# Transformer trunk with latent and neighborhood attention, expert-choice MoE, gated embedding

A Trainium2 kernel in Tile, and a series of changes to it. Each change is traced through the code, then its result is given.

The kernel keeps the residual `x` of 512 tokens by 1024 channels in SBUF and runs `L` layers over it: two attention branches, a routed expert stage with 16 experts of 64 slots, and a tanh-gated addition of `pw`. TensorE does projections, gathers and scatters by one-hot matmuls, with operands split into a rounded part and a remainder for three-term products in `mm3`; VectorE and ScalarE evacuate PSUM, and GpSimd does some SBUF-only elementwise work. Experts 0 to 3 are finished one at a time by `down`, while the hidden values of experts 4 to 15 are kept in `gTs` and multiplied by `moe_w2` in four column blocks `q` over six expert pairs. Large buffers rotate through 15 slots of tag "s8", small statistics through six slots per tag of `small`, and PSUM through eight one-bank slots in four pools. Dependencies between tiles, and the reuse of their slots, order the engines.

## The kernel

This version passes the check below. Parts that the changes do not touch are left out, as marked.

~~~python
from contextlib import ExitStack
import ml_dtypes
import numpy as np
import concourse.bass as bass
import concourse.tile as tile
from concourse import mybir
from concourse._compat import with_exitstack
F32 = mybir.dt.float32
F32R = mybir.dt.float32r
I32 = mybir.dt.int32
BF16 = mybir.dt.bfloat16
AF = mybir.ActivationFunctionType
ALU = mybir.AluOpType
AX = mybir.AxisListType
PSUM = bass.MemoryType.PSUM
P = 128
D = 1024
S = 512
NE = 16
CAP = 64
NEARLY = 5
ONE = 4
NA_ = 6
RING = 15
EARLY_END = ONE * 12 - 4
GATHER_B = 8
BLOCKED = 4
PLE_AT = 13
SPL = 3
GATED = (3, 6)
GW, GH = 64, 8
EPS = 1e-6
WIN = ((0, 192), (64, 256), (192, 256), (320, 192))
MARGIN = (0, 64, 64, 64)
NCH = (2, 3, 3, 2)
FIRST = (0, 0, 1, 2)
BOFF = (0, 192, 192, 448)
SLOT = {(0, 0): 0, (0, 1): 1, (1, 0): 2, (1, 1): 3, (1, 2): 4, (2, 1): 5, (2, 2): 6, (2, 3): 7, (3, 2): 8, (3, 3): 9}
@with_exitstack
def trunk(ctx, tc, a, out, L=2, dbg=None):
    nc = tc.nc
    ve, sc, gp, pe = nc.vector, nc.scalar, nc.gpsimd, nc.tensor
    dma = nc.sync.dma_start
    const = ctx.enter_context(tc.tile_pool(name="const", bufs=1))
    small = ctx.enter_context(tc.tile_pool(name="small", bufs=6))
    s8 = ctx.enter_context(tc.tile_pool(name="s8", bufs=15))
    psA = ctx.enter_context(tc.tile_pool(name="psA", bufs=3, space=PSUM))
    psS = ctx.enter_context(tc.tile_pool(name="psS", bufs=2, space=PSUM))
    psT = ctx.enter_context(tc.tile_pool(name="psT", bufs=2, space=PSUM))
    psO = ctx.enter_context(tc.tile_pool(name="psO", bufs=1, space=PSUM))
    def slot(dt=F32, shape=(P, 4, S)):
        return s8.tile(list(shape), dt, tag="s8", name="s8")
    x = const.tile([P, 4, D], F32, name="x")
    def load_x(c):
        dma(x[:, c, :], a["x"][c * P:(c + 1) * P, :])
    load_x(0)
    def load(name):
        t = const.tile(list(a[name].shape), F32, name=name)
        dma(t, a[name])
        return t
    ident = load("ident")
    def acopy(o, i, scale=1.0):
        sc.activation(o, i, AF.Copy, scale=scale)
    def bc(ap, n):
        return ap.unsqueeze(2).to_broadcast([P, ap.shape[1], n])
    def rstd_of(ss, n, width):
        v = small.tile([P, n], F32, tag="rs_v", name="rs_v")
        ve.tensor_scalar(v, ss, 1.0 / width, EPS, ALU.mult, ALU.add)
        y = small.tile([P, n], F32, tag="rs_y", name="rs_y")
        t = small.tile([P, n], F32, tag="rs_t", name="rs_t")
        yi = y.bitcast(I32)
        ve.tensor_scalar(yi, v.bitcast(I32), 1, None, ALU.arith_shift_right)
        ve.tensor_scalar(yi, yi, -1, 0x5F3759DF, ALU.mult, ALU.add)
        h = small.tile([P, n], F32, tag="rs_h", name="rs_h")
        ve.tensor_scalar(h, v, -0.5, None, ALU.mult)
        for _ in range(3):
            if n == 1:
                ve.scalar_tensor_tensor(t, y, y, h, ALU.mult, ALU.mult)
            else:
                ve.tensor_tensor(t, y, y, ALU.mult)
                ve.tensor_tensor(t, t, h, ALU.mult)
            ve.scalar_tensor_tensor(y, t, 1.5, y, ALU.add, ALU.mult)
        return y
    def split(ps, h, lo):
        acopy(h, ps)
        ve.tensor_sub(lo, ps, h.bitcast(F32))
    def mm3(ps, pairs):
        n = 3 * len(pairs)
        i = 0
        for (sh, sl), (mh, ml) in pairs:
            for s_, m_ in ((sh, mh), (sh, ml), (sl, mh)):
                pe.matmul(ps, s_, m_, start=(i == 0), stop=(i == n - 1))
                i += 1
    first = True
    for l in range(L):
        w_in = a["w_in"][l]
        wst = ExitStack()
        wp = wst.enter_context(tc.tile_pool(name=f"w{l}", bufs=3, reuse_waits="tile"))
        def load_w(src, kc, n):
            raw = wp.tile([P, kc, n], F32, tag="raw", bufs=2, name="raw")
            d = dma(raw, src.rearrange("(k p) n -> p k n", p=P))
            wh = wp.tile([P, kc, n], F32R, tag="wh", name="wh")
            wl = wp.tile([P, kc, n], F32R, tag="wl", name="wl")
            acopy(wh, raw)
            ve.tensor_sub(wl, raw, wh.bitcast(F32))
            return wh, wl, d
        hh = [slot(F32R) for _ in range(2)]
        hl = [slot(F32R) for _ in range(2)]
        hT_h = [hh[k // 4][:, k % 4, :] for k in range(8)]
        hT_l = [hl[k // 4][:, k % 4, :] for k in range(8)]
        with tc.tile_pool(name=f"n{l}", bufs=2, side="right", reuse_waits="tile") as np_:
            grow = np_.tile([P, D], F32, bufs=1, name="grow")
            dma(grow, a["g_mix"][l])
            for c in range(4):
                if first and c:
                    load_x(c)
                ss = small.tile([P, 1], F32, tag="ss", name="ss")
                xn = np_.tile([P, D], F32, tag="xn", name="xn")
                sc.activation(xn, x[:, c, :], AF.Square, accum_out=ss)
                r = rstd_of(ss, 1, D)
                ve.scalar_tensor_tensor(xn, x[:, c, :], r, grow, ALU.mult, ALU.mult)
                cs_ = slice(c * P, (c + 1) * P)
                for q in range(2):
                    ps = psT.tile([P, 4, P], F32, tag="T", name="tp")
                    for k in range(4):
                        pe.transpose(ps[:, k, :], xn[:, (4 * q + k) * P:(4 * q + k + 1) * P], ident)
                    split(ps, hh[q][:, :, cs_], hl[q][:, :, cs_])
        if first:
            first = False
            gains, lgains, tk, iota, wr = (load(n) for n in ("gains", "lgains", "tk", "iota", "w_router"))
        def w_cols(c0, n):
            return [load_w(w_in[i * 512:(i + 1) * 512, c0:c0 + n], 4, n) for i in range(2)]
        def tok_proj(c0, n, sink):
            w = w_cols(c0, n)
            for cc in range(2):
                ps = psA.tile([P, 2, 256], F32, tag="A", name="tokp")
                for j in range(2):
                    c = 2 * cc + j
                    mm3(ps[:, j, :n], [((hT_h[k][:, c * P:(c + 1) * P], hT_l[k][:, c * P:(c + 1) * P]),
                                        (w[k // 4][0][:, k % 4, :], w[k // 4][1][:, k % 4, :])) for k in range(8)])
                sink(2 * cc, ps)
        def t_proj(c0, sink):
            w = w_cols(c0, 256)
            for j in range(2):
                ps = psA.tile([P, S], F32, tag="A", name="tp_")
                mm3(ps, [((w[k // 4][0][:, k % 4, j * P:(j + 1) * P], w[k // 4][1][:, k % 4, j * P:(j + 1) * P]),
                          (hT_h[k], hT_l[k])) for k in range(8)])
                sink(j, ps)
        lt = ExitStack()
        lp = lt.enter_context(tc.tile_pool(name=f"lat{l}", bufs=1, side="right", reuse_waits="tile"))
        lat = lp.tile([P, 4, 704], F32, name="lat")
        tq = lp.tile([P, 2, S], F32, name="tq")
# ... lines 153 to 159 left out
            def halves(j):
                for i in range(2):
                    yield 2 * j + i, slice(64 * i, 64 * i + 64), slice(64 - 64 * i, 128 - 64 * i)
            def sink_q(j, ps):
                for i, r, o in halves(j):
                    acopy(q4[r, i, :], ps[r, :], 0.125)
                    ve.scalar_tensor_tensor(q4[o, i, :], ps[r, :], 0.125, q4[r, i, :].bitcast(F32), ALU.mult, ALU.subtract)
            def sink_k(j, ps):
                for i, r, o in halves(j):
                    acopy(k4[r, i, :], ps[r, :])
                    acopy(k4[o, i, :], ps[r, :])
                    ve.tensor_sub(kl[r, j, :], ps[r, :], k4[r, i, :].bitcast(F32))
# ... lines 172 to 174 left out
        ss = small.tile([P, 8], F32, tag="ss8", name="ss8")
        for c in range(4):
            junk = lp.tile([P, 384], F32, tag="junk", bufs=2, name="junk")
            sc.activation(junk, lat[:, c, 0:384], AF.Square, accum_out=ss[:, c:c + 1])
            junk = lp.tile([P, 384], F32, tag="junk", bufs=2, name="junk")
# ... lines 180 to 182 left out
        latn = lp.tile([P, 4, 640], F32, name="latn")
        kr = lp.tile([P, 4, 4, 32], F32, name="kr")
        t0 = lp.tile([P, 4, 32], F32, name="t0")
        t1 = lp.tile([P, 4, 32], F32, name="t1")
# ... lines 187 to 196 left out
        for k in range(5):
            ps = psT.tile([P, S], F32, tag="T", name="tp")
# ... lines 199 to 203 left out
        krT = psT.tile([P, S], F32, tag="T", name="krT")
# ... lines 205 to 209 left out
        for g in range(4):
            w = load_w(a["wq_up"][l][:, g * 256:(g + 1) * 256], 3, 256)
            for j in range(2):
                ps = psA.tile([P, S], F32, tag="A", name="qup")
# ... lines 214 to 220 left out
        for g in range(2):
            w = load_w(a["wkv_up"][l][:, g * 256:(g + 1) * 256], 2, 256)
            for j in range(2):
                ps = psA.tile([P, S], F32, tag="A", name="kup")
# ... lines 225 to 229 left out
        for g in range(2):
            w = load_w(a["wkv_up"][l][:, 512 + g * 256:512 + (g + 1) * 256], 2, 256)
            for cc in range(2):
                ps = psA.tile([P, 2, 256], F32, tag="A", name="vup")
# ... lines 234 to 240 left out
        def put_y(o, yh, yl):
            acopy(yh, o)
            ve.tensor_sub(yl, o, yh.bitcast(F32))
        with tc.tile_pool(name=f"mla{l}", bufs=2, side="right", reuse_waits="tile") as ap_:
            for pr in range(4):
                for half in range(2):
                    pts = []
                    for hh_ in range(2):
                        h = 2 * pr + hh_
                        pt = ap_.tile([P, 4, 256], F32, tag="pt", bufs=4, name="pt")
                        for cc in range(2):
                            c = 2 * half + cc
                            s = psS.tile([P, S], F32, tag="S", name="s")
                            pe.matmul(s, qx[h // 4][:, h % 4, c * P:(c + 1) * P], kx[h // 4][:, h % 4, :], start=True, stop=True)
                            nm = small.tile([P, 1], F32, tag="nm", name="nm")
                            ve.tensor_reduce(nm, s, AX.X, ALU.max, negate=True)
                            sm = small.tile([P, 1], F32, tag="sm", name="sm")
                            pr_ = ap_.tile([P, S], F32, tag="p", bufs=4, name="p")
                            sc.activation(pr_, s, AF.Exp, bias=nm, accum_out=sm)
                            rs = small.tile([P, 1], F32, tag="rs", name="rs")
                            ve.reciprocal(rs, sm)
                            gp.tensor_scalar(pr_, pr_, rs, 1.0, ALU.mult, ALU.mult)
                            tp = psT.tile([P, 4, P], F32, tag="T", name="tp")
# ... lines 264 to 267 left out
                    o = psO.tile([P, 256], F32, tag="O", name="o")
# ... lines 269 to 282 left out
        mp = mt.enter_context(tc.tile_pool(name=f"m{l}", bufs=3, side="right", reuse_waits="tile"))
        with tc.tile_pool(name=f"na{l}", bufs=2, side="right", reuse_waits="tile") as ap_:
            pad = [ap_.tile([P, NCH[c] * P], F32, tag=f"pad{c}", bufs=1, name=f"pad{c}") for c in range(4)]
            for b in pad:
                gp.memset(b, 0.0)
            for pr in range(4):
                pts = []
                for hh_ in range(2):
                    h = 2 * pr + hh_
                    r = slice(hh_ * 64, hh_ * 64 + 64)
                    bias = ap_.tile([P, 640], F32, tag="bias", name="bias")
                    sc.dma_start(bias, a["bias"][l, h])
                    pt = ap_.tile([P, 10, P], F32, tag="pt", bufs=3, name="pt")
                    for c in range(4):
                        k0, kn = WIN[c]
                        s = psS.tile([P, 256], F32, tag="S", name="s")
# ... lines 299 to 302 left out
                        sb = ap_.tile([P, 256], F32, tag="sb", bufs=3, name="sb")
                        nm = small.tile([P, 1], F32, tag="nm", name="nm")
                        ve.tensor_tensor_reduce(out=sb[:, :kn], in0=s[:, :kn], in1=bias[:, BOFF[c]:BOFF[c] + kn], scale=-1.0,
                                                scalar=3.0e38, op0=ALU.add, op1=ALU.min, accum_out=nm)
                        sm = small.tile([P, 1], F32, tag="sm", name="sm")
                        sc.activation(sb[:, :kn], sb[:, :kn], AF.Exp, scale=-1.0, bias=nm, accum_out=sm)
                        rs = small.tile([P, 1], F32, tag="rs", name="rs")
# ... lines 310 to 313 left out
                        tp = psT.tile([P, 3, P], F32, tag="T", name="tp")
# ... lines 315 to 319 left out
                o = psO.tile([P, S], F32, tag="O", name="o")
# ... lines 321 to 332 left out
        for br, (g0, wo, yh, yl) in enumerate(((2240, a["w_mla_o"][l], yb_h, yb_l), (3264, a["w_na_o"][l], ya_h, ya_l))):
            for g in range(4):
                sg = []
                def gate(j, ps):
                    t = mp.tile([P, S], F32, tag="sg", name="sg")
                    sc.activation(t, ps, AF.Tanh, scale=0.5)
                    sg.append(t)
                t_proj(g0 + g * 256, gate)
                w = load_w(wo[:, g * 256:(g + 1) * 256], 4, 256)
                for j in range(2):
                    m = 2 * g + j
                    ps = psA.tile([P, S], F32, tag="A", name="op")
# ... lines 345 to 357 left out
        rp = rt.enter_context(tc.tile_pool(name=f"r{l}", bufs=1, side="right", reuse_waits="tile"))
        lg = psO.tile([P, 4, NE], F32, tag="O", name="lg")
        ss = small.tile([P, 4, 4], F32, tag="ss16", name="ss16")
        gates = []
        for g in range(4):
            w = [load_w(a["w_out"][l][i * 512:(i + 1) * 512, g * 256:(g + 1) * 256], 4, 256) for i in range(2)]
            gates.append(w[1][2])
            for cc in range(2):
                ps = psA.tile([P, 2, 256], F32, tag="A", name="xo")
# ... lines 367 to 372 left out
                for c in (2 * cc, 2 * cc + 1):
                    junk = rp.tile([P, 256], F32, tag="junk", bufs=2, name="junk")
                    sc.activation(junk, x[:, c, g * 256:(g + 1) * 256], AF.Square, accum_out=ss[:, c, g:g + 1])
            for k in (2 * g, 2 * g + 1):
                ps = psT.tile([P, S], F32, tag="T", name="tp")
                for c in range(4):
                    pe.transpose(ps[:, c * P:(c + 1) * P], x[:, c, k * P:(k + 1) * P], ident)
                t = rp.tile([P, S], F32, tag="h2", bufs=3, name="h2")
                if k % 2:
                    sc.activation(t, ps, AF.Identity, scale=gains[:, 1, l, k:k + 1])
                else:
                    ve.tensor_scalar(t, ps, gains[:, 1, l, k:k + 1], None, ALU.mult)
                for c in range(4):
                    pe.matmul(lg[:, c, :], t[:, c * P:(c + 1) * P], wr[:, l, k, :], start=(k == 0 and c == 0),
                              stop=(k == 7), skip_group_check=True)
        rt.close()
        wst.close()
        if dbg and l == 0:
            dma(dbg["x1"].rearrange("(c p) d -> p c d", p=P), x)
        et = ExitStack()
        ep = et.enter_context(tc.tile_pool(name=f"e{l}", bufs=2, reuse_waits="tile"))
        rt = ExitStack()
        rp = rt.enter_context(tc.tile_pool(name=f"g{l}", bufs=1, side="right", reuse_waits="tile"))
        kt = ExitStack()
        kp = kt.enter_context(tc.tile_pool(name=f"k{l}", bufs=1, side="right", reuse_waits="tile"))
        ft = ExitStack()
        fw = ft.enter_context(tc.tile_pool(name=f"f{l}", bufs=NEARLY, reuse_waits="tile"))
        nw = [0]
        def w_tile(src):
            i = nw[0]
            nw[0] += 1
            early = (i - 12) % (RING + NEARLY) < NEARLY and 12 <= i < EARLY_END
            gate_dma = gates[1 + (i >= GATED[0]) + (i >= GATED[1])]
            t = (fw if early else s8).tile([P, 2, D], F32, tag="w" if early else "s8", name="w")
            with tc.issue_after(gate_dma.ins):
                dma(t, src.rearrange("(k p) n -> p k n", p=P))
            return t
        before = kp.tile([P, 4, S], BF16, name="before")
        sc.dma_start(before, a["before"])
        s4_ = small.tile([P, 4], F32, tag="s4_", name="s4_")
        ve.tensor_reduce(s4_, ss, AX.X, ALU.add)
        rx = rstd_of(s4_, 4, D)
        lgs = ep.tile([P, 4, NE], F32, bufs=1, name="lgs")
        aff = ep.tile([P, 4, NE], F32, bufs=1, name="aff")
        pos = ep.tile([P, 4, NE], F32, bufs=1, name="pos")
        ve.tensor_tensor(lgs, lg, bc(rx, NE), ALU.mult)
        nm = small.tile([P, 4], F32, tag="nm4", name="nm4")
        ve.tensor_reduce(nm, lgs, AX.X, ALU.max, negate=True)
        ve.tensor_tensor(lgs, lgs, bc(nm, NE), ALU.add)
        sc.activation(lgs, lgs, AF.Exp)
        sm = small.tile([P, 4], F32, tag="sm4", name="sm4")
        ve.tensor_reduce(sm, lgs, AX.X, ALU.add)
        ve.reciprocal(sm, sm)
        ve.tensor_tensor(aff, lgs, bc(sm, NE), ALU.mult)
        rowp = psT.tile([P, S], F32, tag="T", name="rowp")
        for c in range(4):
            pe.matmul(rowp[:, c * P:(c + 1) * P], aff[:, c, 0:1].to_broadcast([P, P]), ident, start=(c == 0), stop=(c == 3), skip_group_check=True)
        junk = kp.tile([P, S], F32, tag="row", bufs=3, name="junk")
        rank = small.tile([P, 2, 4], F32, tag="ss16", name="rank")
        for c in range(4):
            ve.tensor_scalar(junk, rowp, aff[:, c, 0:1], 1.0, ALU.is_gt, ALU.add, accum_out=rank[:, 0, c:c + 1])
            ve.scalar_tensor_tensor(junk, rowp, aff[:, c, 0:1], before[:, c, :], ALU.is_equal, ALU.mult, accum_out=rank[:, 1, c:c + 1])
        pos0 = ep.tile([P, 4], F32, bufs=1, name="pos0")
        ve.tensor_tensor(pos0, rank[:, 0, :], rank[:, 1, :], ALU.add)
        g_moe = gains[:, 1, l, :]
        def gather_one(e):
            s0 = rp.tile([P, 4, CAP], F32, tag="s0", bufs=2, name="s0")
            for c in range(4):
                at = pos[:, c, e:e + 1] if e else pos0[:, c:c + 1]
                ve.tensor_scalar(s0[:, c, :], iota, at, rx[:, c:c + 1], ALU.is_equal, ALU.mult)
            xt = rp.tile([P, S], F32, tag="xt", name="xt")
            xg = rp.tile([P, 4, 2, CAP], F32, tag="xg0", bufs=2, name="xg0")
            g2 = g_moe.rearrange("p (h j) -> p j h", h=2)
            n = 1 if e else 2
            w = S // n
            for i in range(n):
                ps = psS.tile([P, w], F32, tag="S", name="gat")
                for c in range(4):
                    for hf in range(2):
                        pe.matmul(ps[hf * 64:(hf + 1) * 64, :], s0[:, c, :], x[:, c, hf * S + i * w:hf * S + (i + 1) * w],
                                  start=(c == 0), stop=(c == 3))
                xv = xt[:, i * w:(i + 1) * w]
                acopy(xv[:, 0:256], ps[:, 0:256])
                if w > 256:
                    ve.tensor_copy(xv[:, 256:], ps[:, 256:])
                m = w // P
                ps = psT.tile([P, m, 2, CAP], F32, tag="T", name="tp")
                for j in range(m):
                    pe.transpose(ps[:, j].rearrange("p a b -> p (a b)"), xv[:, j * P:(j + 1) * P], ident)
                ve.tensor_tensor(xg[:, m * i:m * i + m], ps, g2[:, m * i:m * i + m].unsqueeze(3).to_broadcast([P, m, 2, CAP]), ALU.mult)
            return lambda k: xg[:, k % 4, k // 4, :]
        xg = gather_one(0)
        aT = psT.tile([P, S], F32, tag="T", name="aT")
        for c in range(4):
            pe.transpose(aT[:NE, c * P:(c + 1) * P], aff[:, c, :], ident)
        def row():
            return kp.tile([NE, S], F32, tag="row", bufs=3, name="row")
        cur = row()
        ve.tensor_copy(cur.rearrange("e (r c) -> e r c", r=GH), aT[:NE, :].rearrange("e (c r) -> e r c", r=GH))
        for _ in range(CAP // 8):
            m8 = kp.tile([NE, 8], F32, tag="m8", bufs=2, name="m8")
            ve.max(m8, cur)
            nxt = row()
            ve.match_replace(nxt, m8, cur, -1.0)
            cur = nxt
        sel = row()
        ve.tensor_scalar(sel, cur, 0.0, None, ALU.is_lt)
        cs = row()
        ve.tensor_tensor_scan(cs, sel, sel, 0.0, ALU.add, ALU.max)
        ps1 = row()
        ve.tensor_tensor(ps1.rearrange("e (c r) -> e r c", r=GH), cs.rearrange("e (r c) -> e r c", r=GH),
                         sel.rearrange("e (r c) -> e r c", r=GH), ALU.mult)
        pT = psT.tile([P, 4, NE], F32, tag="T", name="pT")
        for c in range(4):
            pe.transpose(pT[:, c, :], ps1[:, c * P:(c + 1) * P], ident[:NE, :NE])
        ve.tensor_copy(pos, pT)
        ve.tensor_copy(pos[:, :, 0], pos0)
        if dbg and l == 0:
            dma(dbg["pos"], pos.rearrange("p c e -> p (c e)"))
            dma(dbg["aff"], aff.rearrange("p c e -> p (c e)"))
        kt.close()
        def where(pr):
            sv = qp.tile([P, 4, 2, CAP], F32, tag="oh", bufs=4, name="sv")
            for c in range(4):
                ve.tensor_tensor(sv[:, c], bc(pos[:, c, 2 * pr:2 * pr + 2], CAP), iota.unsqueeze(1).to_broadcast([P, 2, CAP]), ALU.is_equal)
            ps = psT.tile([P, S], F32, tag="T", name="tp")
            for c in range(4):
                pe.transpose(ps[:, c * P:(c + 1) * P], sv[:, c].rearrange("p a b -> p (a b)"), ident)
            svT = qp.tile([P, S], F32R, tag="svT", bufs=(NE - BLOCKED) // 2, name="svT")
            acopy(svT, ps)
            ps = psT.tile([P, 2], F32, tag="T", name="val")
            for c in range(4):
                pe.matmul(ps, sv[:, c].rearrange("p a b -> p (a b)"), aff[:, c, 2 * pr:2 * pr + 2], start=(c == 0), stop=(c == 3))
            val = small.tile([P, 1], F32, tag="ss", name="val")
            for ee in range(2):
                r = slice(ee * CAP, (ee + 1) * CAP)
                ve.tensor_scalar(val[r, :], ps[r, ee:ee + 1], 0.5, None, ALU.mult)
            return svT, val
        def gather(pool, e0, n):
            xg = pool.tile([P, 8, n * CAP], F32, tag="xg", bufs=1, name="xg")
            s = ga.tile([P, 4, n, CAP], F32R, tag="sel", bufs=1, name="sel")
            for c in range(4):
                ve.tensor_tensor(s[:, c], bc(pos[:, c, e0:e0 + n], CAP), iota.unsqueeze(1).to_broadcast([P, n, CAP]), ALU.is_equal)
            for k in range(8):
                xh = ga.tile([P, 4, P], F32R, tag="xh", name="xh")
                xl = ga.tile([P, 4, P], F32R, tag="xl", name="xl")
# ... lines 519 to 522 left out
                ps = psS.tile([P, n * CAP], F32, tag="S", name="gat")
# ... lines 524 to 531 left out
        def hidden(e, xg, new=None):
            t13 = []
            for wsrc in (a["moe_w1"], a["moe_w3"]):
                ps = psA.tile([P, S], F32, tag="A", name="t13")
# ... lines 536 to 542 left out
            u = ep.tile([P, S], F32, tag="u", bufs=1, name="u")
# ... lines 544 to 546 left out
            tp = psT.tile([P, 4, 2, CAP], F32, tag="T", name="gT")
            for q in range(4):
                pe.transpose(tp[:, q].rearrange("p a b -> p (a b)"), u[:, q * P:(q + 1) * P], ident)
            gT = new() if new else ep.tile([P, 4, 2, CAP], F32, tag="gT", name="gT")
            acopy(gT, tp)
            return gT
        def down(e, gT, ob):
            po = psA.tile([P, S], F32, tag="A", name="po")
            for k in range(8):
                if k % 2 == 0:
                    w = w_tile(a["moe_w2"][l, e][k * P:(k + 2) * P, :])
                for hf in range(2):
                    pe.matmul(po[hf * 64:(hf + 1) * 64, :], gT[:, k % 4, k // 4, :], w[:, k % 2, hf * S:(hf + 1) * S],
                              start=(k == 0), stop=(k == 7))
            r = slice(e % 2 * 64, e % 2 * 64 + 64)
            acopy(ob[r, 0:S], po[0:64, :])
            ve.tensor_copy(ob[r, S:D], po[64:128, :])
        def scatter(pr, ob):
            svT, val = where(pr)
            for hf in range(2):
                oh = qp.tile([P, S], F32R, tag="oh", bufs=4, name="oh")
                ol = qp.tile([P, S], F32R, tag="oh", bufs=4, name="ol")
# ... lines 569 to 571 left out
                for c in range(4):
                    ps = psS.tile([P, S], F32, tag="S", name="sca")
# ... lines 574 to 578 left out
        def outputs():
            t = s8.tile([P, 2, D], F32, tag="s8", name="ob")
            obs.extend((t[:, 0, :], t[:, 1, :]))
        for e in range(ONE):
# ... lines 583 to 588 left out
            else:
                ft.close()
                qt = ExitStack()
                qp = qt.enter_context(tc.tile_pool(name=f"q{l}", bufs=2, reuse_waits="tile"))
                gt = ExitStack()
                ga = gt.enter_context(tc.tile_pool(name=f"ga{l}", bufs=2, reuse_waits="tile"))
# ... lines 595 to 599 left out
        def load_s(src, k=4):
            raw, h = slot(), slot(F32R)
            lo = slot(F32R) if k == 4 else h[:, k:2 * k, :]
            dma(raw[:, 0:k, :], src.rearrange("(k p) n -> p k n", p=P))
            for i in range(0, k, 2):
                acopy(h[:, i:i + 2, :], raw[:, i:i + 2, :])
                ve.tensor_sub(lo[:, i:i + 2, :], raw[:, i:i + 2, :], h[:, i:i + 2, :].bitcast(F32))
            return h, lo
        room = []
        def kept():
            if not room:
                t = slot(F32, (P, 4, 4, 2, CAP))
                room.extend(t[:, i] for i in range(4))
            return room.pop(0)
        for e in range(ONE, NE):
            if e % 4 == 0 and e < BLOCKED:
                outputs()
            if e == GATHER_B:
                xgB = gather(xt_.enter_context(tc.tile_pool(name=f"x{l}", bufs=1, side="right", reuse_waits="tile")), ONE + NA_, NE - ONE - NA_)
            if e == ONE + NA_:
                gt.close()
                pp = pt_.enter_context(tc.tile_pool(name=f"ple{l}", bufs=2, reuse_waits="tile"))
            i = (e - ONE) % NA_
            xg = xgA if e < ONE + NA_ else xgB
            gT = hidden(e, lambda k: xg[:, k, i * CAP:(i + 1) * CAP], kept if e >= BLOCKED else None)
            if e < BLOCKED:
                down(e, gT, obs[e // 2])
            else:
                gTs.append(gT)
            if e == GATHER_B:
                for pr in range(min(e + 1, BLOCKED) // 2):
                    scatter(pr, obs[pr])
            if e % 2 and GATHER_B < e < BLOCKED:
                scatter(e // 2, obs[e // 2])
            if e == PLE_AT:
                pT_ = load_s(a["p"][l], 2)
                for hf in range(2):
                    w = load_s(a["ple_w"][l][:, hf * S:(hf + 1) * S], 2)
                    pw.append(pp.tile([P, 4, S], F32, tag="pw", name="pw"))
                    for c in range(4):
                        ps = psO.tile([P, S], F32, tag="O", name="pw")
                        cs_ = slice(c * P, (c + 1) * P)
                        mm3(ps, [((pT_[0][:, k, cs_], pT_[1][:, k, cs_]), (w[0][:, k, :], w[1][:, k, :])) for k in range(2)])
                        acopy(pw[hf][:, c, :], ps, 0.5)
        xt_.close()
        hp_ = st.enter_context(tc.tile_pool(name=f"hp{l}", bufs=16, side="right", reuse_waits="tile"))
        pairs = range(BLOCKED // 2, NE // 2)
        wheres = [where(pr) for pr in pairs]
        ss = small.tile([P, 4, 4], F32, tag="ss16", name="ss16")
        G = [slot() for _ in range(2)]
        def load_wg(q):
            raw, h, lo = slot(F32, (P, 2, D)), slot(F32R, (P, 2, D)), slot(F32R, (P, 2, D))
            dma(raw, a["ple_gate_w"][l][q * 256:(q + 1) * 256, :].rearrange("(k p) n -> p k n", p=P))
            for k in range(2):
                g = gains[:, 2, l, 2 * q + k:2 * q + k + 1]
                sc.activation(h[:, k, :], raw[:, k, :], AF.Identity, scale=g)
                ve.scalar_tensor_tensor(lo[:, k, :], raw[:, k, :], g, h[:, k, :].bitcast(F32), ALU.mult, ALU.subtract)
            return h, lo
        def product(hps, w, c, hf):
            ps = psA.tile([P, S], F32, tag="A", name="pg")
            hp, cols = hps[c], slice(hf * S, (hf + 1) * S)
            mm3(ps, [((hp[0][:, k, :], hp[1][:, k, :]), (w[0][:, k, cols], w[1][:, k, cols])) for k in range(2)])
            return ps
        todo = []
        for q in range(4):
            cols = slice(q * 256, (q + 1) * 256)
            parts = []
            for n, pr in enumerate(pairs):
                if n == len(pairs) - 2:
                    wg = load_wg(q)
                po = psA.tile([P, 256], F32, tag="A", name="po")
                ws = []
                for ee in range(2):
                    w = slot(F32, (P, 8, 256))
                    dma(w, a["moe_w2"][l, 2 * pr + ee][:, cols].rearrange("(k p) n -> p k n", p=P))
                    ws.append(w)
                for k in range(8):
                    for ee in range(2):
                        pe.matmul(po[ee * CAP:(ee + 1) * CAP, :], gTs[2 * n + ee][:, k % 4, k // 4, :], ws[ee][:, k, :],
                                  start=(k == 0), stop=(k == 7))
                for _ in range(-(-len(todo) // (len(pairs) - n))):
                    todo.pop(0)()
                o = qp.tile([P, 2, 256], F32R, tag="oh", bufs=4, name="oh")
                sT, val = wheres[n]
                sc.activation(o[:, 0, :], po, AF.Identity, scale=val)
                ve.scalar_tensor_tensor(o[:, 1, :], po, val, o[:, 0, :].bitcast(F32), ALU.mult, ALU.subtract)
                parts += [(sT, o[:, i, :]) for i in range(2)]
                if n % 2 == 0 and n < len(pairs) - 1:
                    continue
                for c in range(0, 4, 2):
                    ps = psS.tile([P, 2, 256], F32, tag="S", name="sca")
                    for j in range(2):
                        for i, (sT, o) in enumerate(parts):
                            pe.matmul(ps[:, j, :], sT[:, (c + j) * P:(c + j + 1) * P], o, start=(i == 0), stop=(i == len(parts) - 1))
                    ve.tensor_tensor(x[:, c:c + 2, cols], ps, x[:, c:c + 2, cols], ALU.add)
                parts = []
            for c in range(4):
                junk = pp.tile([P, S], F32, tag="spl", bufs=SPL, name="junk")
                sc.activation(junk[:, 0:256], x[:, c, cols], AF.Square, accum_out=ss[:, c, q:q + 1])
            if q == 3:
                s4_ = small.tile([P, 4], F32, tag="s4_", name="s4_")
                ve.tensor_reduce(s4_, ss, AX.X, ALU.add)
                r = rstd_of(s4_, 4, D)
                r2 = small.tile([P, 4], F32, tag="s4_", name="s4_")
                ve.tensor_scalar(r2, r, 0.5, None, ALU.mult)
            hps = []
            for c in range(4):
                ps = psT.tile([P, 2, P], F32, tag="T", name="tp")
                for k in range(2):
                    pe.transpose(ps[:, k, :], x[:, c, (2 * q + k) * P:(2 * q + k + 1) * P], ident)
                hp = [hp_.tile([P, 2, P], F32R, tag="hp", name="hp") for _ in range(2)]
                split(ps, *hp)
                hps.append(hp)
            def partial(c, hf, q=q, hps=hps, wg=wg):
                ps, g = product(hps, wg, c, hf), G[hf][:, c, :]
                if q == 0:
                    acopy(g, ps)
                else:
                    ve.tensor_tensor(g, ps, g, ALU.add)
            todo = [lambda c=c, hf=hf, f=partial: f(c, hf) for hf in range(2) for c in range(4)]
        last = l == L - 1
        if last:
            gf = slot()[:, 0:2, :].rearrange("p a b -> p (a b)")
            dma(gf, a["g_final"])
        ts = [slot() for _ in range(2)]
        for c in range(4):
            for hf in range(2):
                ps = product(hps, wg, c, hf)
                t = ts[hf][:, c, :]
                ve.tensor_tensor(t, ps, G[hf][:, c, :], ALU.add)
                sc.activation(t, t, AF.Tanh, scale=r2[:, c:c + 1])
                ve.scalar_tensor_tensor(t, t, 1.0, pw[hf][:, c, :], ALU.add, ALU.mult)
                xv = x[:, c, hf * S:(hf + 1) * S]
                gp.tensor_tensor(xv, xv, t, ALU.add)
            if last:
                ss1 = small.tile([P, 1], F32, tag="ss", name="ss")
                t = slot()[:, 0:2, :].rearrange("p a b -> p (a b)")
                sc.activation(t, x[:, c, :], AF.Square, accum_out=ss1)
                r = rstd_of(ss1, 1, D)
                ve.scalar_tensor_tensor(t, x[:, c, :], r, gf, ALU.mult, ALU.mult)
                dma(out[c * P:(c + 1) * P, :], t)
# ... lines 741 to 744 left out
def _grid(a, axis):
    s = a.shape
    a = a.reshape(s[:axis] + (GH, GW) + s[axis + 1:])
    a = np.swapaxes(a, axis, axis + 1)
    return np.ascontiguousarray(a.reshape(s))
def _constants():
    f = np.float32
    t = np.arange(S)
    row, col = t % GH, t // GH
    freqs = (1.0 / (10000.0 ** (np.arange(0, 16, 2, dtype=f) / f(16)))).astype(f)
    cos, sin = [], []
    for pos in (row, col):
        ang = (pos.astype(f)[:, None] * freqs[None, :]).astype(f)
        co, si = np.cos(ang).astype(f), np.sin(ang).astype(f)
        cos += [co, co]
        sin += [-si, si]
    cos, sin = np.concatenate(cos, 1), np.concatenate(sin, 1)
    scale = f(96 ** -0.5)
    one = np.full((64, S), scale, f)
    ca, sa = (cos * scale).T.astype(f), (sin * scale).T.astype(f)
    tq = np.stack([np.concatenate([one, ca, sa]), np.concatenate([ca, sa, one])], 1)
    tk = np.stack([cos, sin], 1).reshape(4, P, 2, 32).transpose(1, 0, 2, 3)
    seq = row * GW + col
    before = (seq[None, :] < seq[:, None]).astype(ml_dtypes.bfloat16)
    return {
        "before": np.ascontiguousarray(before.reshape(4, P, S).transpose(1, 0, 2)),
        "ident": np.eye(P, dtype=f),
        "tq": np.ascontiguousarray(tq),
        "tk": np.ascontiguousarray(tk),
        "iota": np.tile(np.arange(1, CAP + 1, dtype=f), (P, 1)),
    }
def _swap(w):
    s = w.shape
    return w.reshape(s[:-1] + (2, 2, 8))[..., ::-1, :].reshape(s)
def _bias_index():
    idx = np.full((P, 640), 15 * 31, np.int64)
# ... lines 781 to 791 left out
def _layout(inputs):
    i = {k: np.asarray(v) for k, v in inputs.items()}
    L = i["w_in"].shape[0]
# ... lines 795 to 819 left out
def kernel(**inputs):
# ... lines 821 to 825 left out
    for name, v in arrays.items():
        aps[name] = nc.dram_tensor(f"in_{name}_dram", v.shape, mybir.dt.from_np(v.dtype), kind="ExternalInput").ap()
        maps[f"in_{name}_dram"] = v
    out = nc.dram_tensor("out_0_dram", (S, D), F32, kind="ExternalOutput").ap()
# ... lines 830 to 835 left out
~~~

## The check

Each version is built for the chip and then run in the instruction-level simulator with its race detector on. The run must end, and the outputs must be finite and agree with the reference within bounds. A version can fail by a data race (a PSUM bank conflict among them), a semaphore race, a deadlock, NaN or inf, wrong values, a read of memory that it has not written, or a refusal by the build. The simulator fills memory that was never written with NaN and refuses most reads of bytes that still belong to an earlier tile. Tile gives a tile its slot at its first write; tiles of one tag take their slots in the order in which the code first writes them, while other ready work may be reordered; a deadlock over slots is found when the kernel is built.

## Change 1, to the kernel above

~~~diff
--- before.py
+++ after.py
@@ -440,26 +440,18 @@
             for c in range(4):
                 at = pos[:, c, e:e + 1] if e else pos0[:, c:c + 1]
                 ve.tensor_scalar(s0[:, c, :], iota, at, rx[:, c:c + 1], ALU.is_equal, ALU.mult)
+            ps = psS.tile([P, S], F32, tag="S", name="gat")
+            for c in range(4):
+                for hf in range(2):
+                    pe.matmul(ps[hf * 64:(hf + 1) * 64, :], s0[:, c, :], x[:, c, hf * S:(hf + 1) * S], start=(c == 0), stop=(c == 3))
             xt = rp.tile([P, S], F32, tag="xt", name="xt")
+            acopy(xt[:, 0:256], ps[:, 0:256])
+            ve.tensor_copy(xt[:, 256:512], ps[:, 256:512])
+            ps = psT.tile([P, 4, 2, CAP], F32, tag="T", name="tp")
+            for j in range(4):
+                pe.transpose(ps[:, j].rearrange("p a b -> p (a b)"), xt[:, j * P:(j + 1) * P], ident)
             xg = rp.tile([P, 4, 2, CAP], F32, tag="xg0", bufs=2, name="xg0")
-            g2 = g_moe.rearrange("p (h j) -> p j h", h=2)
-            n = 1 if e else 2
-            w = S // n
-            for i in range(n):
-                ps = psS.tile([P, w], F32, tag="S", name="gat")
-                for c in range(4):
-                    for hf in range(2):
-                        pe.matmul(ps[hf * 64:(hf + 1) * 64, :], s0[:, c, :], x[:, c, hf * S + i * w:hf * S + (i + 1) * w],
-                                  start=(c == 0), stop=(c == 3))
-                xv = xt[:, i * w:(i + 1) * w]
-                acopy(xv[:, 0:256], ps[:, 0:256])
-                if w > 256:
-                    ve.tensor_copy(xv[:, 256:], ps[:, 256:])
-                m = w // P
-                ps = psT.tile([P, m, 2, CAP], F32, tag="T", name="tp")
-                for j in range(m):
-                    pe.transpose(ps[:, j].rearrange("p a b -> p (a b)"), xv[:, j * P:(j + 1) * P], ident)
-                ve.tensor_tensor(xg[:, m * i:m * i + m], ps, g2[:, m * i:m * i + m].unsqueeze(3).to_broadcast([P, m, 2, CAP]), ALU.mult)
+            ve.tensor_tensor(xg, ps, g_moe.rearrange("p (h j) -> p j h", h=2).unsqueeze(3).to_broadcast([P, 4, 2, CAP]), ALU.mult)
             return lambda k: xg[:, k % 4, k // 4, :]
         xg = gather_one(0)
         aT = psT.tile([P, S], F32, tag="T", name="aT")
~~~

The change replaces the loop in `gather_one`, which split the work in two for the first expert, with one full-width pass of matmuls, copies, transposes and a scaled write into `xg`. Two things are to be checked: whether the two 64-partition halves of `ps` accumulate independently in their shared bank, and whether `xg` pairs each transposed block with its gain from `g_moe`.

`s0[:, c, :]` has `CAP` = 64 columns, so each matmul writes 64 partitions: `hf` 0 writes quadrants 0 and 1, `hf` 1 writes quadrants 2 and 3. `ps` is [128, 512] in fp32, one whole bank. The PSUM page of the Trainium skill states that a starting matmul clears written-bits of its bank only in the quadrants it writes. The start of `hf` 1 at `c == 0` therefore leaves the bits of `hf` 0 set, and each half adds up its four chunks.

The two copies of 256 columns fill all 512 columns of `xt`. Row `hf * 64 + slot`, column s of `xt` holds channel hf * 512 + s. Transpose `j` moves columns j * 128 to j * 128 + 127 onto the partitions, so `ps[:, j, hf]` is channel block 4 * hf + j. `g_moe.rearrange("p (h j) -> p j h", h=2)` puts gain 4 * h + j at position (j, h), the same block. The lambda reads block `k` at `[k % 4, k // 4]`, so data, gain and reader agree.

Verdict: it passes the check.

Result: the version passed the check.

## Change 2, to the kernel above

~~~diff
--- before.py
+++ after.py
@@ -21,7 +21,7 @@
 NEARLY = 5
 ONE = 4
 NA_ = 6
-RING = 15
+RING = 14
 EARLY_END = ONE * 12 - 4
 GATHER_B = 8
 BLOCKED = 4
@@ -427,11 +427,13 @@
         rowp = psT.tile([P, S], F32, tag="T", name="rowp")
         for c in range(4):
             pe.matmul(rowp[:, c * P:(c + 1) * P], aff[:, c, 0:1].to_broadcast([P, P]), ident, start=(c == 0), stop=(c == 3), skip_group_check=True)
+        arow = kp.tile([P, S], F32, tag="row", bufs=3, name="arow")
         junk = kp.tile([P, S], F32, tag="row", bufs=3, name="junk")
+        acopy(arow, rowp)
         rank = small.tile([P, 2, 4], F32, tag="ss16", name="rank")
         for c in range(4):
-            ve.tensor_scalar(junk, rowp, aff[:, c, 0:1], 1.0, ALU.is_gt, ALU.add, accum_out=rank[:, 0, c:c + 1])
-            ve.scalar_tensor_tensor(junk, rowp, aff[:, c, 0:1], before[:, c, :], ALU.is_equal, ALU.mult, accum_out=rank[:, 1, c:c + 1])
+            ve.tensor_scalar(junk, arow, aff[:, c, 0:1], 1.0, ALU.is_gt, ALU.add, accum_out=rank[:, 0, c:c + 1])
+            ve.scalar_tensor_tensor(junk, arow, aff[:, c, 0:1], before[:, c, :], ALU.is_equal, ALU.mult, accum_out=rank[:, 1, c:c + 1])
         pos0 = ep.tile([P, 4], F32, bufs=1, name="pos0")
         ve.tensor_tensor(pos0, rank[:, 0, :], rank[:, 1, :], ALU.add)
         g_moe = gains[:, 1, l, :]
~~~

The change sets `RING` to 14 and copies `rowp` into a new tile `arow`, which the ranking comparisons then read. Two things are to be checked: whether the `s8` and `fw` slots that `w_tile` asks for can always be freed by work ahead of them, and whether `arow`, `junk` and the later `row()` tiles fit three slots of tag "row".

`early` tests `(i - 12) % (RING + NEARLY) < NEARLY` for 12 <= i < 44. The period falls from 20 to 19, so `fw` serves indices 12 to 16 and 31 to 35, two groups of five over five slots; index 31 enters `fw` and 36 enters `s8`. `EARLY_END = ONE * 12 - 4` counts twelve loads per expert, so the groups belong to experts 1 and 2. In `down` each `w` is read by four matmuls before the next `w_tile`. The two `obs` share one `s8` tile, which leaves 14 of 15 slots to circulate. A load waits on matmuls of older tiles, and those need no younger load.

`acopy(arow, rowp)` writes `arow` first, the first comparison writes `junk` second, and the first `cur` takes the third "row" slot. The eight comparisons end the use of `arow` and `junk` and read no `row()` tile, so both slots return for `nxt`. Each round then holds `cur` and `nxt`; the end holds `sel`, `cs` and `ps1`, which is three. An fp32 copy with scale 1.0 keeps the compared values.

Verdict: it passes the check.

Result: the version passed the check.

## Change 3, to the kernel above

~~~diff
--- before.py
+++ after.py
@@ -27,6 +27,7 @@
 BLOCKED = 4
 PLE_AT = 13
 SPL = 3
+ON_POOL = (0, 1)
 GATED = (3, 6)
 GW, GH = 64, 8
 EPS = 1e-6
@@ -42,7 +43,7 @@
     ve, sc, gp, pe = nc.vector, nc.scalar, nc.gpsimd, nc.tensor
     dma = nc.sync.dma_start
     const = ctx.enter_context(tc.tile_pool(name="const", bufs=1))
-    small = ctx.enter_context(tc.tile_pool(name="small", bufs=6))
+    small = ctx.enter_context(tc.tile_pool(name="small", bufs=5))
     s8 = ctx.enter_context(tc.tile_pool(name="s8", bufs=15))
     psA = ctx.enter_context(tc.tile_pool(name="psA", bufs=3, space=PSUM))
     psS = ctx.enter_context(tc.tile_pool(name="psS", bufs=2, space=PSUM))
@@ -59,37 +60,41 @@
         dma(t, a[name])
         return t
     ident = load("ident")
+    ident_r = const.tile([P, P], F32R, name="ident_r")
+    nc.vector.tensor_copy(ident_r, ident)
     def acopy(o, i, scale=1.0):
         sc.activation(o, i, AF.Copy, scale=scale)
     def bc(ap, n):
         return ap.unsqueeze(2).to_broadcast([P, ap.shape[1], n])
     def rstd_of(ss, n, width):
-        v = small.tile([P, n], F32, tag="rs_v", name="rs_v")
-        ve.tensor_scalar(v, ss, 1.0 / width, EPS, ALU.mult, ALU.add)
+        h = small.tile([P, n], F32, tag="rs_h", name="rs_h")
+        f = -0.5 / 1.5 ** 6
+        ve.tensor_scalar(h, ss, f / width, f * EPS, ALU.mult, ALU.add)
         y = small.tile([P, n], F32, tag="rs_y", name="rs_y")
         t = small.tile([P, n], F32, tag="rs_t", name="rs_t")
-        yi = y.bitcast(I32)
-        ve.tensor_scalar(yi, v.bitcast(I32), 1, None, ALU.arith_shift_right)
-        ve.tensor_scalar(yi, yi, -1, 0x5F3759DF, ALU.mult, ALU.add)
-        h = small.tile([P, n], F32, tag="rs_h", name="rs_h")
-        ve.tensor_scalar(h, v, -0.5, None, ALU.mult)
-        for _ in range(3):
+        a_ = small.tile([P, n], F32, tag="rs_a", name="rs_a")
+        def step(t):
             if n == 1:
                 ve.scalar_tensor_tensor(t, y, y, h, ALU.mult, ALU.mult)
             else:
                 ve.tensor_tensor(t, y, y, ALU.mult)
                 ve.tensor_tensor(t, t, h, ALU.mult)
-            ve.scalar_tensor_tensor(y, t, 1.5, y, ALU.add, ALU.mult)
+        ve.tensor_scalar(y.bitcast(I32), h.bitcast(I32), -0.5, float(0x5F3759DF - (1 << 22) - (1 << 30)), ALU.mult, ALU.add)
+        step(t)
+        ve.scalar_tensor_tensor(a_, t, 5 / 3, t, ALU.add, ALU.mult)
+        ve.scalar_tensor_tensor(y, a_, 1.25, y, ALU.add, ALU.mult)
+        step(t)
+        ve.scalar_tensor_tensor(y, t, 2 / 3, y, ALU.add, ALU.mult)
         return y
     def split(ps, h, lo):
         acopy(h, ps)
         ve.tensor_sub(lo, ps, h.bitcast(F32))
-    def mm3(ps, pairs):
+    def mm3(ps, pairs, start=True):
         n = 3 * len(pairs)
         i = 0
         for (sh, sl), (mh, ml) in pairs:
             for s_, m_ in ((sh, mh), (sh, ml), (sl, mh)):
-                pe.matmul(ps, s_, m_, start=(i == 0), stop=(i == n - 1))
+                pe.matmul(ps, s_, m_, start=(start and i == 0), stop=(i == n - 1))
                 i += 1
     first = True
     for l in range(L):
@@ -655,13 +660,17 @@
                 sc.activation(h[:, k, :], raw[:, k, :], AF.Identity, scale=g)
                 ve.scalar_tensor_tensor(lo[:, k, :], raw[:, k, :], g, h[:, k, :].bitcast(F32), ALU.mult, ALU.subtract)
             return h, lo
-        def product(hps, w, c, hf):
+        def product(hps, w, c, hf, plus=()):
             ps = psA.tile([P, S], F32, tag="A", name="pg")
             hp, cols = hps[c], slice(hf * S, (hf + 1) * S)
-            mm3(ps, [((hp[0][:, k, :], hp[1][:, k, :]), (w[0][:, k, cols], w[1][:, k, cols])) for k in range(2)])
+            for i, m in enumerate(plus):
+                pe.matmul(ps, ident_r, m, start=(i == 0), stop=False)
+            mm3(ps, [((hp[0][:, k, :], hp[1][:, k, :]), (w[0][:, k, cols], w[1][:, k, cols])) for k in range(2)], not plus)
             return ps
         todo = []
         for q in range(4):
+            if q == 3:
+                Gs = [[slot(F32R) for _ in range(2)] for _ in range(2)]
             cols = slice(q * 256, (q + 1) * 256)
             parts = []
             for n, pr in enumerate(pairs):
@@ -716,6 +725,10 @@
                     acopy(g, ps)
                 else:
                     ve.tensor_tensor(g, ps, g, ALU.add)
+                if q == 2:
+                    h, lo = (i[:, c, :] for i in Gs[hf])
+                    acopy(h, g)
+                    ve.tensor_sub(lo, g, h.bitcast(F32))
             todo = [lambda c=c, hf=hf, f=partial: f(c, hf) for hf in range(2) for c in range(4)]
         last = l == L - 1
         if last:
@@ -724,13 +737,12 @@
         ts = [slot() for _ in range(2)]
         for c in range(4):
             for hf in range(2):
-                ps = product(hps, wg, c, hf)
+                ps = product(hps, wg, c, hf, [g[:, c, :] for g in Gs[hf]])
                 t = ts[hf][:, c, :]
-                ve.tensor_tensor(t, ps, G[hf][:, c, :], ALU.add)
-                sc.activation(t, t, AF.Tanh, scale=r2[:, c:c + 1])
+                sc.activation(t, ps, AF.Tanh, scale=r2[:, c:c + 1])
                 ve.scalar_tensor_tensor(t, t, 1.0, pw[hf][:, c, :], ALU.add, ALU.mult)
                 xv = x[:, c, hf * S:(hf + 1) * S]
-                gp.tensor_tensor(xv, xv, t, ALU.add)
+                (gp if hf in ON_POOL else ve).tensor_tensor(xv, xv, t, ALU.add)
             if last:
                 ss1 = small.tile([P, 1], F32, tag="ss", name="ss")
                 t = slot()[:, 0:2, :].rearrange("p a b -> p (a b)")
~~~

The change rewrites `rstd_of`, cuts `small` to five buffers, and adds the gate's partial sum through `ident_r` matmuls on split copies in `Gs`. Two things are to be checked: whether `s8` has slots for `Gs` beside `G`, the weights and the kept tiles, and whether tag "ss" of `small` has a slot for every `val` in `wheres` live at once.

In the `q == 3` pass, `s8` holds three `kept` tiles for the 12 `gTs`, two `G`, and `h` and `lo` of the older `wg`: seven. The `partial` calls of `q == 2`, run by `todo.pop(0)()` in this pass, write the four `Gs`, which makes 11. At `n == 4`, `load_wg` adds `raw`, `h` and `lo`; `raw` is freed by its four splitting operations, which need no `ws`. Thirteen remain, and two `ws` make 15. The pool has 15, so this place holds.

`pairs` is `range(2, 8)`, so `wheres` builds six `val` tiles of tag "ss", against five slots. Each `val` is read in all four `q` passes, so the first is released only after `q == 3`, `n == 0` has written its `o`. Tiles `o` of tag "oh" are first written in code order, so that one stands behind the `o` of `q == 0`, `n == 5`. That earlier `o` is written with `scale=val` from the sixth `val`. The sixth `val` waits for the first one's last reader, that reader waits behind the sixth `o`, and the sixth `o` waits for the sixth `val`: a closed circle.

Verdict: it deadlocks.

Result: the version deadlocked.

~~~text
DeadlockException: Deadlock detected!
Tile val_6003 (needed by I-6004, InstTensorScalarPtr from kernel.py::514) is waiting for a slot of tag 'ss' of pool 'small' (bufs=5); all of that tag's slots are held by val_5903, val_5923, val_5943, val_5963, val_5983.
If the tiles on a line above must be live at the same time, raise bufs= for their tag or give some of them another tag.
  line 842, in kernel: with tile.TileContext(nc, schedule_with_timeline_sim=True) as tc:
~~~

## Change 4, on top of change 1

~~~diff
--- before.py
+++ after.py
@@ -21,7 +21,7 @@
 NEARLY = 5
 ONE = 4
 NA_ = 6
-RING = 15
+RING = 14
 EARLY_END = ONE * 12 - 4
 GATHER_B = 8
 BLOCKED = 4
@@ -427,11 +427,13 @@
         rowp = psT.tile([P, S], F32, tag="T", name="rowp")
         for c in range(4):
             pe.matmul(rowp[:, c * P:(c + 1) * P], aff[:, c, 0:1].to_broadcast([P, P]), ident, start=(c == 0), stop=(c == 3), skip_group_check=True)
+        arow = kp.tile([P, S], F32, tag="row", bufs=3, name="arow")
         junk = kp.tile([P, S], F32, tag="row", bufs=3, name="junk")
+        acopy(arow, rowp)
         rank = small.tile([P, 2, 4], F32, tag="ss16", name="rank")
         for c in range(4):
-            ve.tensor_scalar(junk, rowp, aff[:, c, 0:1], 1.0, ALU.is_gt, ALU.add, accum_out=rank[:, 0, c:c + 1])
-            ve.scalar_tensor_tensor(junk, rowp, aff[:, c, 0:1], before[:, c, :], ALU.is_equal, ALU.mult, accum_out=rank[:, 1, c:c + 1])
+            ve.tensor_scalar(junk, arow, aff[:, c, 0:1], 1.0, ALU.is_gt, ALU.add, accum_out=rank[:, 0, c:c + 1])
+            ve.scalar_tensor_tensor(junk, arow, aff[:, c, 0:1], before[:, c, :], ALU.is_equal, ALU.mult, accum_out=rank[:, 1, c:c + 1])
         pos0 = ep.tile([P, 4], F32, bufs=1, name="pos0")
         ve.tensor_tensor(pos0, rank[:, 0, :], rank[:, 1, :], ALU.add)
         g_moe = gains[:, 1, l, :]
@@ -688,12 +690,6 @@
             for c in range(4):
                 junk = pp.tile([P, S], F32, tag="spl", bufs=SPL, name="junk")
                 sc.activation(junk[:, 0:256], x[:, c, cols], AF.Square, accum_out=ss[:, c, q:q + 1])
-            if q == 3:
-                s4_ = small.tile([P, 4], F32, tag="s4_", name="s4_")
-                ve.tensor_reduce(s4_, ss, AX.X, ALU.add)
-                r = rstd_of(s4_, 4, D)
-                r2 = small.tile([P, 4], F32, tag="s4_", name="s4_")
-                ve.tensor_scalar(r2, r, 0.5, None, ALU.mult)
             hps = []
             for c in range(4):
                 ps = psT.tile([P, 2, P], F32, tag="T", name="tp")
@@ -709,6 +705,11 @@
                 else:
                     ve.tensor_tensor(g, ps, g, ALU.add)
             todo = [lambda c=c, hf=hf, f=partial: f(c, hf) for hf in range(2) for c in range(4)]
+        s4_ = small.tile([P, 4], F32, tag="s4_", name="s4_")
+        ve.tensor_reduce(s4_, ss, AX.X, ALU.add)
+        r = rstd_of(s4_, 4, D)
+        r2 = small.tile([P, 4], F32, tag="s4_", name="s4_")
+        ve.tensor_scalar(r2, r, 0.5, None, ALU.mult)
         last = l == L - 1
         if last:
             gf = slot()[:, 0:2, :].rearrange("p a b -> p (a b)")
~~~

The change sets `RING` to 14, ranks from a copy `arow` of `rowp`, and moves the computation of `r2` behind the `q` loop. Two things are to be checked: whether the `w_tile` order over `s8` and `fw` leaves every waiting tile a slot that earlier work frees, and whether `ss` is complete and still held when `r2` is computed from it.

With `RING` 14 the period in `early` is 19, and indices 12 to 16 and 31 to 35 go to `fw`: two groups of five over its five slots. `EARLY_END` is 44, twelve loads per expert less the last four, so the second group is loaded for expert 2 into slots that expert 1's matmuls release. Indices 17 to 30 are 14 loads on `s8`; the two `obs` use one more of its 15 slots. In `down` every `w` is read before the next `w_tile`, so no waiting load depends on a younger one. `arow` and `junk` are finished by the eight comparisons, before a fourth "row" tile is wanted.

`ss` is created before the `q` loop under tag "ss16" and receives `ss[:, c, q:q + 1]` from sixteen Square activations. `ve.tensor_reduce(s4_, ss, AX.X, ALU.add)` now stands behind all of them and depends on each write; `ss` is held until that read. The skipped-over transposes, splits and the `todo` list use no `r2`, and the first Tanh follows its computation. `x` is next altered by additions that depend on `r2`, so the sums are those of the same `x`.

Verdict: it passes the check.

Result: the version passed the check.

## Change 5, to the kernel above

~~~diff
--- before.py
+++ after.py
@@ -22,11 +22,19 @@
 ONE = 4
 NA_ = 6
 RING = 15
-EARLY_END = ONE * 12 - 4
+BLOCKED = 4
+EARLY_END = ONE * 8 + min(ONE, BLOCKED) * 4 - 4
 GATHER_B = 8
-BLOCKED = 4
 PLE_AT = 13
 SPL = 3
+EF = 2
+CHAIN = 32
+START = 11
+WARM = (3,)
+HP = True
+ON_POOL = (0, 1, 2, 3, 4, 5, 6, 7)
+OHB = 3
+OVER = (6, 4, 4, 4)
 GATED = (3, 6)
 GW, GH = 64, 8
 EPS = 1e-6
@@ -63,33 +71,38 @@
         sc.activation(o, i, AF.Copy, scale=scale)
     def bc(ap, n):
         return ap.unsqueeze(2).to_broadcast([P, ap.shape[1], n])
-    def rstd_of(ss, n, width):
-        v = small.tile([P, n], F32, tag="rs_v", name="rs_v")
-        ve.tensor_scalar(v, ss, 1.0 / width, EPS, ALU.mult, ALU.add)
+    def rstd_of(ss, n, width, scale=1.0):
+        with tc.high_priority() if HP else ExitStack():
+            return rstd_of_(ss, n, width, scale)
+    def rstd_of_(ss, n, width, scale):
+        h = small.tile([P, n], F32, tag="rs_h", name="rs_h")
+        f = -0.5 / 1.5 ** 6 / scale ** 2
+        ve.tensor_scalar(h, ss, f / width, f * EPS, ALU.mult, ALU.add)
         y = small.tile([P, n], F32, tag="rs_y", name="rs_y")
         t = small.tile([P, n], F32, tag="rs_t", name="rs_t")
-        yi = y.bitcast(I32)
-        ve.tensor_scalar(yi, v.bitcast(I32), 1, None, ALU.arith_shift_right)
-        ve.tensor_scalar(yi, yi, -1, 0x5F3759DF, ALU.mult, ALU.add)
-        h = small.tile([P, n], F32, tag="rs_h", name="rs_h")
-        ve.tensor_scalar(h, v, -0.5, None, ALU.mult)
-        for _ in range(3):
+        a_ = small.tile([P, n], F32, tag="rs_a", name="rs_a")
+        def step(t):
             if n == 1:
                 ve.scalar_tensor_tensor(t, y, y, h, ALU.mult, ALU.mult)
             else:
                 ve.tensor_tensor(t, y, y, ALU.mult)
                 ve.tensor_tensor(t, t, h, ALU.mult)
-            ve.scalar_tensor_tensor(y, t, 1.5, y, ALU.add, ALU.mult)
+        ve.tensor_scalar(y.bitcast(I32), h.bitcast(I32), -0.5, float(0x5F3759DF - (1 << 22) - (1 << 30)), ALU.mult, ALU.add)
+        step(t)
+        ve.scalar_tensor_tensor(a_, t, 5 / 3, t, ALU.add, ALU.mult)
+        ve.scalar_tensor_tensor(y, a_, 1.25, y, ALU.add, ALU.mult)
+        step(t)
+        ve.scalar_tensor_tensor(y, t, 2 / 3, y, ALU.add, ALU.mult)
         return y
     def split(ps, h, lo):
         acopy(h, ps)
         ve.tensor_sub(lo, ps, h.bitcast(F32))
-    def mm3(ps, pairs):
+    def mm3(ps, pairs, start=True):
         n = 3 * len(pairs)
         i = 0
         for (sh, sl), (mh, ml) in pairs:
             for s_, m_ in ((sh, mh), (sh, ml), (sl, mh)):
-                pe.matmul(ps, s_, m_, start=(i == 0), stop=(i == n - 1))
+                pe.matmul(ps, s_, m_, start=(start and i == 0), stop=(i == n - 1))
                 i += 1
     first = True
     for l in range(L):
@@ -655,10 +668,12 @@
                 sc.activation(h[:, k, :], raw[:, k, :], AF.Identity, scale=g)
                 ve.scalar_tensor_tensor(lo[:, k, :], raw[:, k, :], g, h[:, k, :].bitcast(F32), ALU.mult, ALU.subtract)
             return h, lo
-        def product(hps, w, c, hf):
+        def product(hps, w, c, hf, plus=()):
             ps = psA.tile([P, S], F32, tag="A", name="pg")
             hp, cols = hps[c], slice(hf * S, (hf + 1) * S)
-            mm3(ps, [((hp[0][:, k, :], hp[1][:, k, :]), (w[0][:, k, cols], w[1][:, k, cols])) for k in range(2)])
+            for i, m in enumerate(plus):
+                pe.matmul(ps, ident, m, start=(i == 0), stop=False)
+            mm3(ps, [((hp[0][:, k, :], hp[1][:, k, :]), (w[0][:, k, cols], w[1][:, k, cols])) for k in range(2)], not plus)
             return ps
         todo = []
         for q in range(4):
@@ -724,13 +739,12 @@
         ts = [slot() for _ in range(2)]
         for c in range(4):
             for hf in range(2):
-                ps = product(hps, wg, c, hf)
+                ps = product(hps, wg, c, hf, [G[hf][:, c, :]])
                 t = ts[hf][:, c, :]
-                ve.tensor_tensor(t, ps, G[hf][:, c, :], ALU.add)
-                sc.activation(t, t, AF.Tanh, scale=r2[:, c:c + 1])
+                sc.activation(t, ps, AF.Tanh, scale=r2[:, c:c + 1])
                 ve.scalar_tensor_tensor(t, t, 1.0, pw[hf][:, c, :], ALU.add, ALU.mult)
                 xv = x[:, c, hf * S:(hf + 1) * S]
-                gp.tensor_tensor(xv, xv, t, ALU.add)
+                (gp if hf in ON_POOL else ve).tensor_tensor(xv, xv, t, ALU.add)
             if last:
                 ss1 = small.tile([P, 1], F32, tag="ss", name="ss")
                 t = slot()[:, 0:2, :].rearrange("p a b -> p (a b)")
~~~

The change rewrites `rstd_of` as a shorter iteration at high priority and adds `G` inside `product` by an `ident` matmul. Two things are to be checked: whether the rescaled seed and polynomials of `rstd_of_` yield the reciprocal root of the mean square plus `EPS`, and whether the `mm3` matmuls issued without a start add onto the `G` values in `ps`.

With `scale` 1.0, `h` is -0.5 * w, where w = v / 1.5^6 and v is the mean square plus `EPS`. Read as an integer, negative `h` is b - 2^31, with b the bits of 0.5 * w. Times -0.5 plus the constant gives 0x5F3759DF - 2^22 - b / 2, which is 0x5F3759DF minus half the bits of w: the seed for 1/sqrt(w), within four percent. With s = w * y * y, the first factor 5/4 - 5s/6 + s^2/4 is 2/3 of the third-order step. The second, `t` + 2/3, is 4/9 of Newton's factor for 1.5 * `y`. Together they leave 1.5^-3 / sqrt(w) = 1/sqrt(v), with an error near 1e-8 before fp32 rounding.

`pe.matmul(ps, ident, m, start=(i == 0), stop=False)` writes `G` into all 128 partitions and 512 columns of one bank and sets their bits. `not plus` is False for the one-element list, so none of the six `mm3` matmuls starts. The Trainium skill's PSUM page states that such matmuls add where the bit is set. They cover the same region and follow in PE order, so `ps` holds the sum that Tanh reads.

Verdict: it passes the check.

Result: the version passed the check.

## Change 6, to the kernel above

~~~diff
--- before.py
+++ after.py
@@ -21,7 +21,7 @@
 NEARLY = 5
 ONE = 4
 NA_ = 6
-RING = 15
+RING = 14
 EARLY_END = ONE * 12 - 4
 GATHER_B = 8
 BLOCKED = 4
@@ -696,12 +696,6 @@
             for c in range(4):
                 junk = pp.tile([P, S], F32, tag="spl", bufs=SPL, name="junk")
                 sc.activation(junk[:, 0:256], x[:, c, cols], AF.Square, accum_out=ss[:, c, q:q + 1])
-            if q == 3:
-                s4_ = small.tile([P, 4], F32, tag="s4_", name="s4_")
-                ve.tensor_reduce(s4_, ss, AX.X, ALU.add)
-                r = rstd_of(s4_, 4, D)
-                r2 = small.tile([P, 4], F32, tag="s4_", name="s4_")
-                ve.tensor_scalar(r2, r, 0.5, None, ALU.mult)
             hps = []
             for c in range(4):
                 ps = psT.tile([P, 2, P], F32, tag="T", name="tp")
@@ -717,6 +711,11 @@
                 else:
                     ve.tensor_tensor(g, ps, g, ALU.add)
             todo = [lambda c=c, hf=hf, f=partial: f(c, hf) for hf in range(2) for c in range(4)]
+        s4_ = small.tile([P, 4], F32, tag="s4_", name="s4_")
+        ve.tensor_reduce(s4_, ss, AX.X, ALU.add)
+        r = rstd_of(s4_, 4, D)
+        r2 = small.tile([P, 4], F32, tag="s4_", name="s4_")
+        ve.tensor_scalar(r2, r, 0.5, None, ALU.mult)
         last = l == L - 1
         if last:
             gf = slot()[:, 0:2, :].rearrange("p a b -> p (a b)")
~~~

The change sets `RING` to 14 and moves the computation of `s4_`, `r` and `r2` from inside the last `q` iteration to after the loop. Two things are to be checked: whether `r2` is derived from all sixteen columns of `ss` before the final Tanh reads it, and whether `w_tile` under the new period can always obtain its `s8` or `fw` slot.

`ss[:, c, q:q + 1]` is written by one Square activation for each of four `c` and four `q`, sixteen columns. The moved reduce stands after the loop, so it reads `ss` behind every one of these writes and depends on them. What it now follows, the transposes, `split` and the last `todo` list, uses neither `s4_` nor `r2`, and the lambdas of `q == 3` are never popped. The Tanh with `scale=r2[:, c:c + 1]` comes later in the code and depends on the write of `r2`. Tag "s4_" still has three tiles a layer over six slots.

The period `RING + NEARLY` is 19. For 12 <= i < 44 the `fw` indices are 12 to 16 and 31 to 35, five and five over five slots, loaded for experts 1 and 2 at the twelve loads each that `EARLY_END` counts. Between them, 17 to 30 are 14 loads on `s8`, whose fifteenth slot serves the one tile of `obs`. In `down`, four matmuls read each `w` before the next is asked for. Such a wait for a slot thus points at older matmuls, which need no younger load.

Verdict: it passes the check.

Result: the version passed the check.

## Change 7, on top of change 4

~~~diff
--- before.py
+++ after.py
@@ -27,6 +27,7 @@
 BLOCKED = 4
 PLE_AT = 13
 SPL = 3
+ON_POOL = (0, 1)
 GATED = (3, 6)
 GW, GH = 64, 8
 EPS = 1e-6
@@ -42,7 +43,7 @@
     ve, sc, gp, pe = nc.vector, nc.scalar, nc.gpsimd, nc.tensor
     dma = nc.sync.dma_start
     const = ctx.enter_context(tc.tile_pool(name="const", bufs=1))
-    small = ctx.enter_context(tc.tile_pool(name="small", bufs=6))
+    small = ctx.enter_context(tc.tile_pool(name="small", bufs=5))
     s8 = ctx.enter_context(tc.tile_pool(name="s8", bufs=15))
     psA = ctx.enter_context(tc.tile_pool(name="psA", bufs=3, space=PSUM))
     psS = ctx.enter_context(tc.tile_pool(name="psS", bufs=2, space=PSUM))
~~~

The change adds a constant `ON_POOL` and lowers the buffer count of the `small` pool from six to five. Two things are to be checked: whether the `val` tiles that `wheres` holds across the `q` loop all have slots under tag "ss", and whether `nm`, `sm` and `rs` in the attention loops are released in time for reuse with five slots per tag.

`BLOCKED` is 4 and `NE` is 16, so `pairs` is `range(2, 8)` and `wheres` calls `where` six times. Each call writes one `val` under tag "ss" of `small`, which now has five slots. In the `q` loop, `val` number n is read by the Identity activation and by `ve.scalar_tensor_tensor` in each of four passes. None is released before the pass `q == 3`, so five fill the tag and the sixth waits for the first.

The first is released after the `o` of `q == 3`, `n == 0`. Tiles `o` share tag "oh" and are first written in code order, so the `o` of `q == 0`, `n == 5` comes before it. That `o` is written from the sixth `val`, which has no slot. The sixth `val` waits for the late `o`, the late `o` for the early one, and the early `o` for the sixth `val`: the circle is closed.

In the latent attention loop, `nm` ends at the Exp activation, `sm` at `ve.reciprocal` and `rs` at `gp.tensor_scalar`. No such reader needs a later tile of its tag, so five slots serve there.

Verdict: it deadlocks.

Result: the version deadlocked.

~~~text
DeadlockException: Deadlock detected!
Tile val_6016 (needed by I-6017, InstTensorScalarPtr from kernel.py::504) is waiting for a slot of tag 'ss' of pool 'small' (bufs=5); all of that tag's slots are held by val_5916, val_5936, val_5956, val_5976, val_5996.
If the tiles on a line above must be live at the same time, raise bufs= for their tag or give some of them another tag.
  line 824, in kernel: with tile.TileContext(nc, schedule_with_timeline_sim=True) as tc:
~~~

## Change 8, on top of change 5

~~~diff
--- before.py
+++ after.py
@@ -22,19 +22,12 @@
 ONE = 4
 NA_ = 6
 RING = 15
+EARLY_END = ONE * 12 - 4
+GATHER_B = 8
 BLOCKED = 4
-EARLY_END = ONE * 8 + min(ONE, BLOCKED) * 4 - 4
-GATHER_B = 8
 PLE_AT = 13
 SPL = 3
-EF = 2
-CHAIN = 32
-START = 11
-WARM = (3,)
-HP = True
-ON_POOL = (0, 1, 2, 3, 4, 5, 6, 7)
-OHB = 3
-OVER = (6, 4, 4, 4)
+ON_POOL = (0, 1)
 GATED = (3, 6)
 GW, GH = 64, 8
 EPS = 1e-6
@@ -50,7 +43,7 @@
     ve, sc, gp, pe = nc.vector, nc.scalar, nc.gpsimd, nc.tensor
     dma = nc.sync.dma_start
     const = ctx.enter_context(tc.tile_pool(name="const", bufs=1))
-    small = ctx.enter_context(tc.tile_pool(name="small", bufs=6))
+    small = ctx.enter_context(tc.tile_pool(name="small", bufs=5))
     s8 = ctx.enter_context(tc.tile_pool(name="s8", bufs=15))
     psA = ctx.enter_context(tc.tile_pool(name="psA", bufs=3, space=PSUM))
     psS = ctx.enter_context(tc.tile_pool(name="psS", bufs=2, space=PSUM))
@@ -71,12 +64,9 @@
         sc.activation(o, i, AF.Copy, scale=scale)
     def bc(ap, n):
         return ap.unsqueeze(2).to_broadcast([P, ap.shape[1], n])
-    def rstd_of(ss, n, width, scale=1.0):
-        with tc.high_priority() if HP else ExitStack():
-            return rstd_of_(ss, n, width, scale)
-    def rstd_of_(ss, n, width, scale):
+    def rstd_of(ss, n, width):
         h = small.tile([P, n], F32, tag="rs_h", name="rs_h")
-        f = -0.5 / 1.5 ** 6 / scale ** 2
+        f = -0.5 / 1.5 ** 6
         ve.tensor_scalar(h, ss, f / width, f * EPS, ALU.mult, ALU.add)
         y = small.tile([P, n], F32, tag="rs_y", name="rs_y")
         t = small.tile([P, n], F32, tag="rs_t", name="rs_t")
~~~

The change trims the constants, drops the priority wrapper and `scale` argument of `rstd_of`, limits `ON_POOL` to two entries, and gives `small` five buffers. Two things are to be checked: whether the code that remains is independent of the removed names and argument, and whether every `val` held by `wheres` through the `q` loop has its own slot under tag "ss".

`HP` was read only in the wrapper, which goes with it; the printed code names none of `EF`, `CHAIN`, `START`, `WARM`, `OHB` or `OVER`. The printed calls `rstd_of(ss, 1, D)` and `rstd_of(s4_, 4, D)` pass no `scale`, and `-0.5 / 1.5 ** 6` equals the former `f` at 1.0. `EARLY_END` is 48 - 4 = 44, the value that 32 + 16 - 4 gave, and `hf` takes only 0 and 1, both in `ON_POOL`. The printed code that remains needs nothing that was removed.

`where` runs for pairs 2 to 7 and writes six `val` tiles of tag "ss", while `small` now has five slots per tag. All four `q` passes read each `val`, so the first is let go only after the `o` of `q == 3`, `n == 0`. By code order within tag "oh", that `o` follows the `o` of `q == 0`, `n == 5`, whose activation takes `scale=val` from the sixth tile. The sixth `val` thus waits for the first to be released, that release waits behind the sixth `o`, and the sixth `o` waits for the sixth `val`. No step of this circle can move.

Verdict: it deadlocks.

Result: the version deadlocked.

~~~text
DeadlockException: Deadlock detected!
Tile val_6001 (needed by I-6002, InstTensorScalarPtr from kernel.py::512) is waiting for a slot of tag 'ss' of pool 'small' (bufs=5); all of that tag's slots are held by val_5901, val_5921, val_5941, val_5961, val_5981.
If the tiles on a line above must be live at the same time, raise bufs= for their tag or give some of them another tag.
  line 834, in kernel: with tile.TileContext(nc, schedule_with_timeline_sim=True) as tc:
~~~
